# A change to a kernel

A Trainium2 kernel in Tile. Each change is traced through the code before it is run; then its result is given, and at the end why.

## The inputs

From the reference program:

~~~python
D_MODEL = 1024
BATCH = 1
SEQ = 2048
DEPTH = 2
DEC_BATCH = 8
DEC_SEQ = 8
PAST_LEN = 16384
PAGE_SIZE = 128
N_MIXERS = 2
N_A_LAYERS = (DEPTH + N_MIXERS - 1) // N_MIXERS
N_B_LAYERS = DEPTH // N_MIXERS
N_MEM = 256
X_WIDTH = D_MODEL // 4
X_HEADS = 4
X_HEAD_DIM = X_WIDTH // X_HEADS
GDN_WIDTH = 3 * D_MODEL // 4
GDN_DK = 128
GDN_DV = 128
GDN_HEADS = GDN_WIDTH // GDN_DV
QKV_WIDTH = GDN_HEADS * (2 * GDN_DK + GDN_DV)
GDN_CONV = 4
GDN_CHUNK = 64
SC_WIDTH = 3 * D_MODEL // 4
SC_CONV = 3
BRANCH_WIDTH = GDN_WIDTH + X_WIDTH
COLS_A = QKV_WIDTH + 2 * GDN_HEADS + BRANCH_WIDTH + X_WIDTH
COLS_B = 3 * SC_WIDTH + BRANCH_WIDTH + X_WIDTH
EPS = 1e-6
kernel_name = 'hybrid_gdn_shortconv_memxattn_step'
_drawn_inputs = setup_inputs
def setup_inputs(seed: int = 0) -> dict:
    key = jax.random.key(seed)
    ks = jax.random.split(key, 24)
    def nrm(k, shape, scale):
        return jax.random.normal(k, shape, jnp.float32) * scale
    dt = jnp.exp(jax.random.uniform(ks[11], (N_A_LAYERS, GDN_HEADS), jnp.float32,
                                    np.log(1e-3), np.log(1e-1)))
    return {
        'x_prompt': nrm(ks[0], (BATCH, SEQ, D_MODEL), 1.0),
        'x_sample': nrm(ks[1], (DEC_BATCH, DEC_SEQ, D_MODEL), 1.0),
        'mem_prompt': nrm(ks[2], (BATCH, N_MEM, D_MODEL), 1.0),
        'state_gdn': nrm(ks[3], (N_A_LAYERS, DEC_BATCH, GDN_HEADS, GDN_DK, GDN_DV), 0.05),
        'state_gdn_conv': nrm(ks[4], (N_A_LAYERS, DEC_BATCH, GDN_CONV - 1, QKV_WIDTH), 1.0),
        'state_sconv': nrm(ks[5], (N_B_LAYERS, DEC_BATCH, SC_CONV - 1, SC_WIDTH), 1.0),
        'cache_mem_k': nrm(ks[6], (DEPTH, DEC_BATCH, N_MEM, X_HEADS, X_HEAD_DIM), 1.0),
        'cache_mem_v': nrm(ks[7], (DEPTH, DEC_BATCH, N_MEM, X_HEADS, X_HEAD_DIM), 1.0),
        'norm_g': 1.0 + nrm(ks[8], (DEPTH, D_MODEL), 0.02),
        'w_in_a': nrm(ks[9], (N_A_LAYERS, D_MODEL, COLS_A), D_MODEL ** -0.5),
        'conv_w_a': nrm(ks[10], (N_A_LAYERS, GDN_CONV, QKV_WIDTH), GDN_CONV ** -0.5),
        'a_log': jnp.log(jax.random.uniform(ks[12], (N_A_LAYERS, GDN_HEADS), jnp.float32, 1.0, 16.0)),
        'dt_bias': dt + jnp.log(-jnp.expm1(-dt)),
        'o_norm_g': 1.0 + nrm(ks[13], (N_A_LAYERS, GDN_DV), 0.02),
        'w_in_b': nrm(ks[14], (N_B_LAYERS, D_MODEL, COLS_B), D_MODEL ** -0.5),
        'conv_w_b': nrm(ks[15], (N_B_LAYERS, SC_CONV, SC_WIDTH), SC_CONV ** -0.5),
        'mem_norm_g': 1.0 + nrm(ks[16], (D_MODEL,), 0.02),
        'w_mem_kv': nrm(ks[17], (DEPTH, D_MODEL, 2 * X_WIDTH), D_MODEL ** -0.5),
        'w_out': nrm(ks[18], (DEPTH, BRANCH_WIDTH, D_MODEL), BRANCH_WIDTH ** -0.5),
        'final_norm_g': 1.0 + nrm(ks[19], (D_MODEL,), 0.02),
    }
def setup_inputs(seed=0):
    import zlib
    import numpy as np
    out = dict(_drawn_inputs(seed))
    spreads = {}
    factors = {'o_norm_g': 3.9, 'mem_norm_g': 8.116, 'final_norm_g': 8.02, 'cache_mem_k': 3.434}
    for name, (base, spread) in spreads.items():
        noise = np.random.default_rng([zlib.crc32(name.encode()), seed]).standard_normal(out[name].shape)
        drawn = base * np.exp(spread * noise) if base else spread * noise
        out[name] = __import__('jax').numpy.asarray(drawn.astype(out[name].dtype))
    for name, factor in factors.items():
        out[name] = (out[name] * factor).astype(out[name].dtype)
    return out
~~~

## The kernel

This version passes the check below. Parts that the changes do not touch are left out, as marked.

~~~python
from contextlib import ExitStack, contextmanager
import numpy as np
import concourse.bass as bass
import concourse.tile as tile
from concourse import bass_isa, mybir
from concourse._compat import with_exitstack
from concourse.masks import make_identity
F16 = mybir.dt.float16
F32 = mybir.dt.float32
F32R = mybir.dt.float32r
I32 = mybir.dt.int32
AF = mybir.ActivationFunctionType
# ... lines 13 to 16 left out
P = 128
D = 1024
KB = 8
NT = 4
TOK = 512
NS = 64
SB = 8
HEADS = 6
NMEM = 256
NCHK = 16
EPS = 1e-6
TARGET = 13
HOP = 250.0
EXTRA = 50.0
HOPS = {("PE", "DVE"): 200.0, ("PE", "ACT"): 200.0, ("ACT", "PE"): 230.0, ("DVE", "PE"): 210.0, ("DVE", "ACT"): 150.0,
        ("DVE", "POOL"): 170.0, ("ACT", "POOL"): 170.0, ("ACT", "DVE"): 150.0, ("POOL", "DVE"): 60.0, ("POOL", "PE"): 100.0,
# ... lines 33 to 38 stand in the diff
NSTR = 2
W_FIRST = 0
W_LOW, W_HIGH, W_AHEAD = 4, 0, 3
ATT_A, MEM_A = 5, 3
ATT_B, MEM_B = 5, 3
class Flag:
    def __init__(self):
        self.on = False
        self.t = 0.0
    def ok(self):
        return self.on
class Credit:
    def __init__(self, fl, n):
        self.fl = fl
        self.n = n
        self.t = 0.0
    def get(self, k=1):
        while self.n < k or self.t > self.fl.cur.t:
            yield Need(self, k)
        self.n -= k
    def put(self, k=1, after=0.0):
        self.n += k
        self.t = self.fl.cur.t + after
class Need:
    def __init__(self, credit, k):
        self.credit, self.k = credit, k
# ... lines 65 to 69 left out
class Job:
    def __init__(self, prio, gen, t, seq, name):
        self.prio, self.gen, self.t, self.seq, self.name = prio, gen, t, seq, name
        self.eng = None
        self.ready = t
        self.on = None
def where(g):
    while g.gi_yieldfrom is not None and hasattr(g.gi_yieldfrom, "gi_frame"):
        w = g.gi_frame.f_lineno
        g = g.gi_yieldfrom
    return f"{w}>{g.gi_frame.f_lineno}"
class Flow:
# ... lines 82 to 87 stand in the diff
        j = self.cur
# ... lines 89 to 94 stand in the diff
        j = self.cur
        t, e = j.t, j.eng
        yield
        j.t, j.eng = t, e
    def urge(self, name, prio):
        for j in self.jobs:
# ... lines 101 to 103 left out
    def spawn(self, prio, gen, name=""):
        self.seq += 1
        done = Flag()
        j = Job(prio, self._wrap(gen, done), self.cur.t, self.seq, name)
        self.jobs.append(j)
        self.jobs.sort(key=lambda x: (x.prio, x.seq))
        return done
    def _wrap(self, gen, done):
        yield from gen
        self.set(done)
# ... lines 114 to 119 stand in the diff
            best, nxt = None, None
            for j in self.jobs:
                if j.on is not None:
                    if not j.on.ok():
                        continue
                    j.ready = max(j.ready, j.on.t + (HOP if isinstance(j.on, Flag) else 0.0))
                    j.on = None
                r = j.ready
                if j.prio >= 4 and j.prio < 9:
                    r = max(r, self.clk["DVE"] - 800.0, self.clk["ACT"] - 800.0, self.clk["POOL"] - 800.0)
# ... lines 130 to 132 left out
                nxt = r if nxt is None else min(nxt, r)
            if best is None:
                assert nxt is not None, "stuck: " + ", ".join(f"{j.name}:{where(j.gen)}" for j in self.jobs)
                self.clk["PE"] = nxt
# ... lines 137 to 139 left out
            best.eng = None
# ... lines 141 to 147 left out
            else:
                best.ready = best.t + (HOP if best.eng is not None else 0.0)
# ... lines 150 to 157 left out
class Eng:
    def __init__(self, fl, name, eng, in_psum):
        self._a = (fl, name, eng, in_psum)
    def __getattr__(self, fn):
        fl, name, eng, in_psum = self._a
        f = getattr(eng, fn)
        def cost(out, args, kw):
            n = count(out)
            aps = [out] + [x for x in args if is_ap(x)]
            if name == "ACT":
                own = sum(1 for k in ("scale", "bias", "accum_out") if is_ap(kw.get(k)))
# ... lines 169 to 181 left out
            if fn == "tensor_tensor":
                h = sum(1 for x in aps if x.dtype == F16)
                return 150.0 + (2.1, 1.88, 1.88, 1.66)[h] * n
            return 120.0 + {"tensor_copy": 3.3, "affine_select": 2.3, "tensor_scalar": 3.5}.get(fn, 1.0) * n
        def call(out, *args, **kw):
            fl.op(name, cost(out, args, kw))
# ... lines 188 to 196 left out
):
# ... lines 198 to 201 left out
    sp = ctx.enter_context(tc.tile_pool(name="sp", bufs=2))
    gp = ctx.enter_context(tc.tile_pool(name="gp", bufs=2))
    tp = ctx.enter_context(tc.tile_pool(name="tp", bufs=2))
# ... lines 205 to 207 left out
    ctx.enter_context(tc.manual_schedule(engines={ET.PE, ET.DVE, ET.Activation, ET.Pool, ET.SP}))
    fl = Flow()
# ... lines 210 to 212 left out
    V = Eng(fl, "DVE", nc.vector, in_psum)
    A = Eng(fl, "ACT", nc.scalar, in_psum)
    G = Eng(fl, "POOL", nc.gpsimd, in_psum)
    def mm(out, lhsT, rhs, start=True, stop=True):
# ... lines 217 to 219 left out
        fl.op("PE", 3.0 + (max(n, 64) / 2.4 if rhs.dtype == F16 else max(n, 128) / 0.6))
        nc.tensor.matmul(out, lhsT=lhsT, rhs=rhs, start=start, stop=stop)
    def tr(out, in_, ident):
        fl.op("PE", 109.0)
        nc.tensor.transpose(out, in_, ident)
    def dma(out, in_):
# ... lines 226 to 229 left out
        fl.clk["DMA"] = max(fl.clk["DMA"], t) + n / 300.0
        nc.sync.dma_start(out, in_)
        return fl.clk["DMA"] + 2000.0
    def until(t):
        return max(0.0, t - fl.cur.t)
    def wait(*flags):
        for f in flags:
            if not f.on or f.t + HOP > fl.cur.t:
                yield f
    NPC, NTMP, NW = 11, 4, 8
    pc = Credit(fl, NPC)
    tmpc = Credit(fl, NTMP)
    srawc = Credit(fl, 2)
    wrawc = Credit(fl, 2)
    whlc = Credit(fl, NW)
    ppc = Credit(fl, 2)
    gc_ = Credit(fl, 4)
    Sc = Credit(fl, 2)
    bigc = Credit(fl, 4)
    GDN = (5, 5, 3, 6, 6, 4)
    GDN0 = (2, 2, 1, 2, 2, 2)
    XO = 2
    NK1 = sum(GDN) + XO
    gdnc = kdc, vtc, uc, Mc, ddc, ulc = [Credit(fl, n) for n in GDN0]
    x1c = Credit(fl, NK1 - sum(GDN0))
    NKQ = 14
    NK2 = 4
    o4c = Credit(fl, 2)
    def const(shape, dt, name):
        return cp.tile(shape, dt, tag=name, name=name)
    def bc(ap, shape):
        return ap.to_broadcast(shape)
    def col(ap, n):
        return ap.rearrange("p (o f) -> p o f", o=1).to_broadcast([ap.shape[0], n, ap.shape[1]])
# ... lines 264 to 267 left out
    def pbank():
        return psum("pp", [P, TOK], 2, "psp")
# ... lines 270 to 273 left out
    def piece(name, w=TOK):
        return sp.tile([P, w], F32, tag="pc", name=name, bufs=NPC)
    def tmp(name, w=TOK):
        return sp.tile([P, w], F32, tag="tmp", name=name, bufs=NTMP)
    def k1(name, dt=F32):
        return gp.tile([P, 2, P], dt, tag="k1", name=name, bufs=NK1)
    def k2(name, dt=F32):
        return gp.tile([P, 4, P], dt, tag="k2", name=name, bufs=NK2)
    def kq16(name):
        return gp.tile([P, 2, P], F16, tag="kq", name=name, bufs=NKQ)
    def kh(name, bufs=2):
        return gp.tile([P, P], F32, tag=name, name=name, bufs=bufs)
    def big(name):
        return bigp.tile([P, 2, KB, TOK], F16, tag="big", name=name)
    def tiny(tag, n=4, bufs=3):
        return tp.tile([P, n], F32, tag=tag, name=tag, bufs=bufs)
    def hs_tile(name):
        return sp.tile([P, 2, KB, NS], F16, tag="hs", name=name, bufs=1)
# ... lines 292 to 305 left out
    def pow2(am, n, sc_out, inv_out):
        m = tp.tile([P, n], F32, tag="p2m", name="p2m")
        V.tensor_scalar(m, am, 1e-30, None, op0=ALU.max)
        b = tp.tile([P, n], F32, tag="p2b", name="p2b")
        V.tensor_scalar(b.bitcast(I32), m.bitcast(I32), 0x7F800000, None, op0=ALU.bitwise_and)
        V.tensor_scalar(inv_out.bitcast(I32), b.bitcast(I32), -(TARGET << 23), None, op0=ALU.add)
        V.tensor_scalar(sc_out.bitcast(I32), inv_out.bitcast(I32), -1, 254 << 23, op0=ALU.mult, op1=ALU.add)
    def absmax_all(src_col, n, name):
        am = tp.tile([P, n], F32, tag="am", name=name)
        G.partition_all_reduce(am, src_col, P, bass_isa.ReduceOp.absmax)
        return am
    def gain_scale(g, name):
        mx = tp.tile([P, 1], F32, tag="gmx", name="gmx")
        V.tensor_reduce(mx, g, axis=AX.X, op=ALU.max, apply_absolute_value=True)
        V.tensor_scalar(mx, mx, 32.0, None, op0=ALU.mult)
        am = absmax_all(mx, 1, "gam")
        sc = const([P, 1], F32, name + "_s")
        inv = const([P, 1], F32, name + "_i")
        pow2(am, 1, sc, inv)
        gs = const([P, KB], F32, name + "_g")
        V.tensor_scalar(gs, g, sc, None, op0=ALU.mult)
        return gs, inv
# ... lines 328 to 330 left out
    class W:
        def __init__(self, ap, inv_h, ncols=P):
            self.ap, self.inv_h, self.ncols = ap, inv_h, ncols
            self.ready = Flag()
        def free(self):
            whlc.put()
    def prep(w, raw):
        n = w.ncols
        mx = tp.tile([P, 1], F32, tag="wmx", name="wmx")
        V.tensor_reduce(mx, raw, axis=AX.XY, op=ALU.max, apply_absolute_value=True)
        yield
        am = absmax_all(mx, 1, "wam")
        sc = tp.tile([P, 1], F32, tag="wsc", name="wsc")
        w.inv = tp.tile([P, 1], F32, tag="winv", name="winv", bufs=9)
        yield
        pow2(am, 1, sc, w.inv)
        if w.inv_h is not None:
            w.isc = tp.tile([P, 1], F32, tag="wisc", name="wisc", bufs=9)
# ... lines 349 to 368 left out
    class Mem:
        def __init__(self, u):
            self.u = u
            self.ncols = P
            self.ap = mem_d[:, :, u * P:(u + 1) * P]
            self.ready = Flag()
        def free(self):
            whlc.put()
# ... lines 377 to 387 left out
    def use(w):
        asked[0] = max(asked[0], w.at + 1)
        fl.urge("weights", urgency())
        yield from wait(w.ready)
    def weights(ws):
# ... lines 393 to 402 left out
        for i, w in enumerate(ws):
# ... lines 404 to 407 left out
            if isinstance(w, Mem):
                yield from wait(fl.spawn(2, mem_norm(w, raw), "mem"))
# ... lines 410 to 417 left out
    WA = [[W(wa_d[i], inv0) for i in gr] for gr in groupsA]
    WB = [[W(wb_d[i], inv1) for i in gr] for gr in groupsB]
    WO = [[W(wo_d[l, k], None) for k in range(KB)] for l in range(2)]
# ... lines 421 to 424 left out
    for l, (Wl, att, at) in enumerate(((WA, ATT_A, MEM_A), (WB, ATT_B, MEM_B))):
# ... lines 426 to 435 left out
    def proj(ps, w, H, every=1):
        for k in range(KB):
            mm(ps, w.t[:, 0, k], H[:, 0, k], start=k == 0, stop=False)
            mm(ps, w.t[:, 0, k], H[:, 1, k], start=False, stop=False)
            mm(ps, w.t[:, 1, k], H[:, 0, k], start=False, stop=k == KB - 1)
            if k % every == every - 1 and k < KB - 1:
                yield 0
# ... lines 443 to 486 left out
    def norm_split(X, flags, N, gs, get_H, summer=None, free=None, tm=None):
# ... lines 488 to 490 left out
        H = yield from get_H()
# ... lines 492 to 504 left out
        yield from wait(*[fl.spawn(fl.cur.prio, strand(i), "norm") for i in range(NSTR)])
        gc_.put()
    H = [None] * (NT + 1)
    Hf = [Flag() for _ in range(NT + 1)]
# ... lines 509 to 537 left out
    def xs_norm():
        yield from wait(Hf[XS_AFTER])
# ... lines 540 to 548 left out
        H[NT] = hs_cur[0]
# ... lines 550 to 554 left out
    def kv_proj(l):
# ... lines 556 to 580 left out
        v_ = tmp("vf").rearrange("p (z f) -> p z f", z=2)
# ... lines 582 to 627 left out
    def make_masks():
# ... lines 629 to 631 left out
        V.tensor_scalar(identK, ident, MS, None, op0=ALU.mult)
# ... lines 633 to 642 left out
        prev = ident
        for li in range(6):
# ... lines 645 to 653 left out
            prev = cur
# ... lines 655 to 661 left out
    cwa = const([P, 18, 4], F32, "cwa")
    cwb = const([P, 6, 3], F32, "cwb")
    og = const([P, 1], F32, "og")
# ... lines 665 to 673 left out
        V.tensor_scalar(cwa, cwa, 0.5, None, op0=ALU.mult)
# ... lines 675 to 684 left out
    tab_ok = [Flag() for _ in range(NT + 1)]
    ea = const([P, HEADS], F32, "ea")
    def tables(t, small_done):
# ... lines 688 to 691 left out
        yield from wait(Hf[t])
# ... lines 693 to 726 left out
        V.tensor_tensor(za, za, z, op=ALU.min)
# ... lines 728 to 732 left out
        V.tensor_scalar(e1, e1, 1.0, None, op0=ALU.add)
        V.reciprocal(bt, e1)
        u1 = tmpt("u1")
        V.tensor_scalar(u1, y1, 1.0, None, op0=ALU.add)
# ... lines 737 to 743 left out
        V.tensor_tensor(l1, l1, um, op=ALU.mult)
        V.tensor_scalar(u1, u1, 1.0, None, op0=ALU.is_equal)
        V.tensor_tensor(l1, l1, u1, op=ALU.add)
        V.tensor_tensor(l1, l1, y1, op=ALU.mult)
        V.tensor_scalar(z, z, 0.0, None, op0=ALU.max)
        V.tensor_tensor(l1, l1, z, op=ALU.add)
        V.tensor_tensor(gt, l1, col(ea, n_c), op=ALU.mult)
# ... lines 751 to 755 left out
        if sample:
            G.memset(Gc, 0.0)
            G.memset(Gt, 0.0)
            gm8 = tp.tile([NS, HEADS, SB], F32, tag="gm8", name="gm8", bufs=1)
            for h in range(HEADS):
                V.tensor_scalar(gm8[:, h], bsel, g[:NS, 0, h:h + 1], None, op0=ALU.mult)
        yield
        yield from gc_.get()
        ps = gbank("psG")
        if sample:
            mm(ps[:NS, 2, 0:6], triU8, g[:NS, 0])
            mm(ps[:NS, 2, 8:14], bd8[:NS, :NS], g[:NS, 0])
            mm(ps[:, 3, :HEADS * SB], ones[:NS, :], gm8.rearrange("p h b -> p (h b)"))
# ... lines 769 to 775 left out
        else:
            V.tensor_copy(Gc[:NS, 0], ps[:NS, 2, 0:6])
            V.tensor_copy(Gt[:NS, 0], ps[:NS, 2, 8:14])
            A.activation(eGls.rearrange("p h b -> p (h b)"), ps[:, 3, :HEADS * SB], AF.Exp)
# ... lines 780 to 782 left out
        V.tensor_tensor(Gt, Gt, Gc, op=ALU.subtract)
# ... lines 784 to 786 left out
        x1c.put(2)
    br_sp = [dp.tile([NT, KB, P, TOK], F32, tag=f"br{l}", name=f"br_sp{l}") for l in range(2)]
    brs_sp = [dp.tile([P, KB, NS], F32, tag=f"brs{l}", name=f"brs_sp{l}") for l in range(2)]
    x1_sp = dp.tile([NT, P, KB, TOK], F32, tag="x1", name="x1_sp")
    x1s_sp = dp.tile([P, KB, NS], F32, tag="x1s", name="x1s_sp")
    mxbr = [const([P, NT + 1, KB], F32, f"mxbr{l}") for l in range(2)]
    br_ok = [[[Flag() for _ in range(KB)] for _ in range(NT + 1)] for _ in range(2)]
    wgsc = Credit(fl, 4)
    def finish_br(l, t, blk, br):
        V.tensor_reduce(mxbr[l][:, t, blk:blk + 1], br, axis=AX.X, op=ALU.max, apply_absolute_value=True)
        dma(br_sp[l][t, blk] if t < NT else brs_sp[l][:, blk], br)
        fl.set(br_ok[l][t][blk], 2500.0)
        (pc if t < NT else wgsc).put(1, 2500.0)
    def half_isc(w):
        hi = tp.tile([P, 1], F32, tag="hisc", name="hisc", bufs=4)
        V.tensor_scalar(hi, w.isc, 0.5, None, op0=ALU.mult)
        return hi
    def gate_evac(ps, hisc, wg, N):
        A.activation(wg, ps[:, :N], AF.Tanh, scale=hisc)
        yield
        V.scalar_tensor_tensor(wg, wg, 1.0, ps[:, :N], op0=ALU.add, op1=ALU.mult)
        ppc.put()
    def gate(w, hisc, Ht, N):
        if N == TOK:
            yield from pc.get()
            wg = piece("wg")
        else:
            yield from wgsc.get()
            wg = sp.tile([P, N], F32, tag="wgs", name="wgs", bufs=4)
        yield from use(w)
        yield from ppc.get()
        ps = pbank()
        yield from proj(ps[:, :N], w, Ht)
        done = fl.spawn(0, gate_evac(ps, hisc, wg, N), "gate")
        return wg, done
    def evac(ps, dst):
        A.activation(dst[:, 0], ps, AF.Copy, scale=2.0 ** -QK)
        yield
        V.scalar_tensor_tensor(dst[:, 1], ps, 2.0 ** -QK, dst[:, 0], op0=ALU.mult, op1=ALU.subtract)
        ppc.put()
        yield 0
    def attn_chunk(l, c, xq, sa, ov, wgs, need, last, t):
        yield from wait(*need)
        cs = slice(c * P, (c + 1) * P)
        sm = tiny("asm")
        yield from gc_.get(2)
        psa = [gbank("psc").rearrange("p (z c) f -> p z (c f)", z=2) for _ in range(2)]
        for p in range(2):
            for a in range(2):
                r = slice(64 * a, 64 * a + 64)
                kv = KV[l][0]
                mm(psa[a][:, p], xq[p][r, 0, cs], kv[r, 0, p], start=True, stop=False)
# ... lines 839 to 845 stand in the diff
            V.scalar_tensor_tensor(mx, mx, -1.0, sa, op0=ALU.mult, op1=ALU.mult)
            mxs.append(mx)
        yield from Sc.get()
        bank = sbank("po")
        po = bank[:, 0:2].rearrange("p c (h f) -> p (c h) f", h=2)
        px = bank[:, 2:4]
        for a in range(2):
            yield from Mc.get(2)
            pe = [half("ape") for _ in range(2)]
            for p in range(2):
                A.activation(pe[p], psa[a][:, p], AF.Exp, scale=sa[:, p:p + 1], bias=mxs[a][:, p:p + 1],
# ... lines 857 to 864 left out
            Mc.put(2)
            yield
            yield from Mc.get(2)
            ph, pl = [gp.tile([P, 4, P], F16, tag="k1", name="apT", bufs=NK1) for _ in range(2)]
# ... lines 869 to 873 left out
            for p in range(2):
                hd = 2 * p + a
                ds = slice(hd * 64, hd * 64 + 64)
                for m in range(2):
                    vv = KV[l][1][:, :, m, ds]
                    mm(po[:, hd], ph[:, 2 * p + m], vv[:, 0], start=m == 0, stop=False)
                    mm(po[:, hd], ph[:, 2 * p + m], vv[:, 1], start=False, stop=False)
                    mm(po[:, hd], pl[:, 2 * p + m], vv[:, 0], start=False, stop=m == 1)
            Mc.put(2)
        rs = tiny("ars", bufs=2)
# ... lines 884 to 892 left out
        yield
        for p in range(2):
            V.scalar_tensor_tensor(wgs[p][:, cs], px[:, p], ov[:, p:p + 1], wgs[p][:, cs], op0=ALU.mult, op1=ALU.mult)
        Sc.put()
        if last:
# ... lines 898 to 904 stand in the diff
        yield from o4c.get()
        yield from gc_.get()
        sT = k2("sT").rearrange("p (z c) f -> p z (c f)", z=2)
        psT = gbank("psT").rearrange("p c f -> p (c f)").rearrange("p (m b q f) -> p m b q f", m=2, b=SB, q=2)
        for q in range(4):
# ... lines 910 to 931 left out
        mx = tiny("smx", 2, bufs=2)
        V.tensor_reduce(mx, pR.rearrange("p (z m) f -> p z (m f)", z=2), axis=AX.X, op=ALU.max)
        V.tensor_scalar(mx, mx, -0.125, None, op0=ALU.mult)
        sm = tiny("ssm", 2, bufs=2)
# ... lines 936 to 987 left out
    def attn_group(l, ws, Hs, Hfs, kv_done):
        for w in ws[2:]:
            yield from use(w)
        with fl.aside():
            hscs = [half_isc(ws[2]), half_isc(ws[3])]
        sa, ov = [const([P, 2], F32, f"{nm}{l}") for nm in ("sa", "ov")]
        def scales():
            yield from wait(kv_done)
            for p in range(2):
                yield from wait(ws[p].ready)
                V.scalar_tensor_tensor(sa[:, p:p + 1], ws[p].isc, 0.125 * 4.0 ** QK, kisc[l][:, p:p + 1], op0=ALU.mult, op1=ALU.mult)
                V.tensor_tensor(ov[:, p:p + 1], hscs[p], visc[l][:, p:p + 1], op=ALU.mult)
        scaled = fl.spawn(2, scales(), "scales")
        chunks = []
        for t in range(NT):
            yield from wait(Hfs[t])
            xq, need = [], [scaled]
            for p in range(2):
                yield from pc.get()
                xq.append(sp.tile([P, 2, TOK], F16, tag="pc", name="xq", bufs=NPC))
                yield from ppc.get()
                ps = pbank()
                yield from proj(ps, ws[p], Hs[t])
                need.append(fl.spawn(3, evac(ps, xq[p]), "xq"))
            wgs = []
            for p in range(2):
                wg, d = yield from gate(ws[2 + p], hscs[p], Hs[t], TOK)
# ... lines 1015 to 1021 stand in the diff
                bigc.put()
        yield from wait(Hfs[NT])
        yield from xoc.get()
        xbd = k1("xbd").rearrange("p z f -> p (z f)").rearrange("p (b q f) -> p b q f", b=SB, q=2)
        with fl.aside():
            G.memset(xbd, 0.0)
        need = [kv_done] + chunks[-1:]
        for p in range(2):
            yield from ppc.get()
            ps = pbank()
            yield from proj(ps[:, :NS], ws[p], Hs[NT])
            def ev(ps=ps, p=p):
                pv = ps[:, :NS].rearrange("p (b s) -> p b s", s=8)
                for a in range(2):
                    r = slice(64 * a, 64 * a + 64)
                    A.activation(xbd[r, :, p, 8 * a:8 * a + 8], pv[r], AF.Copy, scale=ws[p].isc[r])
                ppc.put()
                yield 0
            need.append(fl.spawn(3, ev(), "xbd"))
        wgs = []
        for p in range(2):
            wg, d = yield from gate(ws[2 + p], hscs[p], Hs[NT], NS)
            wgs.append(wg)
            need.append(d)
        for w in ws:
            w.free()
        return fl.spawn(2, attn_sample(l, xbd, wgs, hscs, need), "attn_s")
    gcp = const([P, 18, 3], F32, "gcp")
    def conv_silu(blk, ps, w, cw, t, prev, halo, dst):
        if t < NT:
            yield from tmpc.get()
            acc = tmp("cacc")
            A.activation(acc, ps, AF.Copy, scale=cw[:, 3:4])
            yield
            for j in (2, 1, 0):
                o = 3 - j
                V.scalar_tensor_tensor(acc[:, o:], ps[:, :TOK - o], cw[:, j:j + 1], acc[:, o:], op0=ALU.mult, op1=ALU.add)
                if prev is not None:
                    V.scalar_tensor_tensor(acc[:, :o], prev[:, j:], cw[:, j:j + 1], acc[:, :o], op0=ALU.mult, op1=ALU.add)
                yield 0
            V.tensor_copy(halo, ps[:, TOK - 3:])
            ppc.put()
            if t == NT - 1:
                V.tensor_scalar(gcp[:, blk], halo, w.isc, None, op0=ALU.mult)
        else:
            yield from srawc.get()
            raw = sp.tile([P, SB, 11], F32, tag="raws", name="raws", bufs=2)
            dma(raw[:, :, 0:3], gc_d[:, blk])
            A.activation(raw[:, :, 3:], ps[:, :NS].rearrange("p (b s) -> p b s", s=8), AF.Copy, scale=w.isc)
            ppc.put()
            yield 3000.0
            dma(gcs_o[:, blk], raw[:, :, 8:11])
            acc = sp.tile([P, SB, 8], F32, tag="caccs", name="caccs", bufs=2)
            tap = lambda j: raw[:, :, j:j + 8]
            A.activation(acc, tap(0), AF.Copy, scale=cwa[:, blk, 0:1])
            yield
            for j in range(1, 4):
                yield 0
                V.scalar_tensor_tensor(acc, tap(j), cwa[:, blk, j:j + 1], acc, op0=ALU.mult, op1=ALU.add)
            acc = acc.rearrange("p b s -> p (b s)")
        yield
        A.activation(dst, acc, AF.Tanh)
        yield
        V.scalar_tensor_tensor(dst, dst, 1.0, acc, op0=ALU.add, op1=ALU.mult)
        (tmpc if t < NT else srawc).put()
    def rows(x, n, C):
        return x[:n, :n].rearrange("p (o f) -> p o f", o=1).to_broadcast([n, C, n])
    class Item:
        def __init__(self, h, t, kt, qt, v):
            self.h, self.t, self.k, self.q, self.v = h, t, kt, qt, v
            self.C = C = 4 if t < NT else 1
            self.n = P if t < NT else NS
            self.hc = min(C, 2)
            self.nh = C // self.hc
            self.c0 = 1 + 4 * t if t < NT else 0
            self.cs = [slice(c * self.n, (c + 1) * self.n) for c in range(C)]
            for nm in ("kd", "vt", "aq", "u", "M", "dd"):
                setattr(self, nm, [None] * self.nh)
            for nm in ("M_ok", "kd_ok", "vt_ok", "aq_ok", "u_ok", "rinv_ok", "D_ok"):
                setattr(self, nm, [Flag() for _ in range(self.nh)])
            self.rq_ok = Flag()
        def at(self, x, c):
            return x[c // self.hc][:, c % self.hc]
    def wy_decay(it):
        n, hc, h = it.n, it.hc, it.h
        yield from ddc.get(it.nh)
        for i in range(it.nh):
            c0 = it.c0 + i * hc
            gm = [kq16("gm") for _ in range(2)]
            for w in range(2):
                gv = ghl[:n, w, c0:c0 + hc, h].rearrange("p (c o) -> p c o", o=1)
                G.tensor_tensor(gm[w][:n, :hc, :n], rows(sLh, n, hc), bc(gv, [n, hc, n]), op=ALU.mult)
            yield
            yield from gc_.get()
            pd = gbank("pd")
            mm(pd[:n, :hc, :n], identh[:n, :n], rows(negm if n == P else negm8, n, hc), start=True, stop=False)
            for z in range(hc):
                mm(pd[:n, z, :n], gm[0][:n, z, :n], triUh[:n, :n], start=False, stop=False)
                mm(pd[:n, z, :n], gm[1][:n, z, :n], triUh[:n, :n], start=False, stop=z == hc - 1)
            it.dd[i] = k1("dd")
            yield
            A.activation(it.dd[i][:n, :hc, :n], pd[:n, :hc, :n], AF.Exp, scale=1.0 / GS)
            gc_.put()
            fl.set(it.D_ok[i])
    def wy_k(it, ready):
        n, hc, h, C, c0 = it.n, it.hc, it.h, it.C, it.c0
        sse, rk = tiny("sse"), tiny("rk")
        it.b, it.rinv = tiny("bb", bufs=5), tiny("rinv")
# ... lines 1130 to 1174 left out
    def wy_q(it, ready):
        n, hc, h, C = it.n, it.hc, it.h, it.C
        ssq = tiny("ssq")
        it.rq = tiny("rq", bufs=5)
        yield from wait(ready)
        yield from gc_.get()
        pq = gbank("pqt")
        for c in range(C):
            tr(pq[:n, c], it.q[:, it.cs[c]], ident)
        yield
        jk = kh("jk", 1)
        for c in range(C):
            A.activation(jk[:n], pq[:n, c], AF.Square, accum_out=ssq[:n, c:c + 1])
        gc_.put()
        yield
        V.tensor_scalar(ssq[:n, :C], ssq[:n, :C], EPS, None, op0=ALU.add)
        yield
        with fl.aside():
            G.tensor_tensor(it.rq[:n, :C], ssq[:n, :C], mhalf[:n, :C], op=ALU.pow)
            fl.set(it.rq_ok)
        idc = rows(ident, n, hc)
        for i in range(it.nh):
            yield from wait(it.M_ok[i])
            with fl.aside():
                G.tensor_tensor(it.dd[i][:n, :hc, :n], it.dd[i][:n, :hc, :n], idc, op=ALU.add)
        yield from gc_.get()
        pqk = gbank("pqk")
        for c in range(C):
            mm(pqk[:n, c, :n], it.k[:, it.cs[c]], it.q[:, it.cs[c]])
        yield 900.0
        for i in range(it.nh):
            it.aq[i] = it.dd[i]
            V.tensor_tensor(it.aq[i][:n, :hc, :n], pqk[:n, i * hc:(i + 1) * hc, :n], it.dd[i][:n, :hc, :n], op=ALU.mult)
            fl.set(it.aq_ok[i])
        gc_.put()
    def wy_v(it, ready):
        n, hc, C = it.n, it.hc, it.C
        yield from wait(ready, it.rinv_ok[0])
        yield from vtc.get(it.nh)
        yield from gc_.get()
        pv = gbank("pv")
        for c in range(C):
            tr(pv[:n, c], it.v[:, it.cs[c]], ident)
        if it.t < NT:
            pc.put()
        yield
        for i in range(it.nh):
            it.vt[i] = k1("vt")
            for z in range(hc):
                c = i * hc + z
                A.activation(it.vt[i][:n, z], pv[:n, c], AF.Copy, scale=it.rinv[:n, c:c + 1])
            fl.set(it.vt_ok[i])
        gc_.put()
    def wy_inv(it, i):
# ... lines 1229 to 1251 left out
        fl.cur.eng = "PE"
# ... lines 1253 to 1328 left out
        it.u[i] = k1("u1")
# ... lines 1330 to 1334 left out
    def scan(it, prev, tail_args):
        h = it.h
        yield from wait(*prev)
# ... lines 1338 to 1392 left out
        fl.spawn(3, head_tail(it, o4, sso, *tail_args), "tail")
    def head_tail(it, o4, sso, wg, ogh, gate_done):
        C, n, h, t = it.C, it.n, it.h, it.t
        yield from wait(it.rq_ok)
        m = tp.tile([P, 4], F32, tag="hm", name="hm")
# ... lines 1398 to 1400 left out
        r = tp.tile([P, 4], F32, tag="hr", name="hr")
# ... lines 1402 to 1417 left out
        N = C * n
        src = po.rearrange("p c f -> p (c f)")[:, :N]
        V.scalar_tensor_tensor(wg, src, ogh, wg, op0=ALU.mult, op1=ALU.mult)
        gc_.put()
        yield 0
        finish_br(0, t, h, wg)
    def scan_sample(it, kq, prev, tail_args):
        n, c, h = NS, 0, it.h
        yield from wait(*prev)
# ... lines 1427 to 1431 left out
        ps = sbank("psS")
        pcv = ps[:, 0].rearrange("p (z f) -> p z f", z=2)
        for b in range(SB):
            bs = slice(b * 8, b * 8 + 8)
            mm(pcv[:, :, bs], S0[:, b], kq[:, :, bs])
# ... lines 1437 to 1460 left out
        sso = tiny("sso")
# ... lines 1462 to 1464 left out
        fl.spawn(3, head_tail(it, o4, sso, *tail_args), "tail_s")
# ... lines 1466 to 1478 left out
                V.scalar_tensor_tensor(S0[:, bb], S0[:, bb], eGls[:, h, bb:bb + 1], pS[:, b], op0=ALU.mult, op1=ALU.add)
            Sc.put()
            yield
        dma(sgs_o[h], S0)
        for cr in (kdc, vtc, ddc, uc):
# ... lines 1484 to 1545 stand in the diff
    scp = const([P, 6, 2], F32, "scp")
    scs = sci
    def mul_evac(ps, dst, scale):
        A.activation(dst, ps, AF.Copy, scale=scale)
        ppc.put()
        yield 0
    def sconv_mix(j, t, cg, psx, wx, prev, nh, cg_done, x_free, accs):
        yield from wait(cg_done)
        if t < NT:
            yield from pc.get()
            raw = piece("raw")
            V.scalar_tensor_tensor(raw, psx, wx.isc, cg, op0=ALU.mult, op1=ALU.mult)
            ppc.put()
# ... lines 1559 to 1563 left out
            G.tensor_copy(nh, raw[:, TOK - 2:])
            yield
            for i in (1, 0):
                o = 2 - i
                V.scalar_tensor_tensor(acc[:, o:], raw[:, :TOK - o], cwb[:, j, i:i + 1], acc[:, o:], op0=ALU.mult, op1=ALU.add)
                if prev is not None:
                    V.scalar_tensor_tensor(acc[:, :o], prev[:, i:], cwb[:, j, i:i + 1], acc[:, :o], op0=ALU.mult, op1=ALU.add)
                yield 0
            pc.put()
        else:
            yield from srawc.get()
            raw = sp.tile([P, SB, 11], F32, tag="raws", name="raws", bufs=2)
            G.tensor_copy(raw[:, :, 0:2], sci[:, j])
            V.scalar_tensor_tensor(raw[:, :, 2:10], psx[:, :NS].rearrange("p (b s) -> p b s", s=8), wx.isc,
                                   cg.rearrange("p (b s) -> p b s", s=8), op0=ALU.mult, op1=ALU.mult)
            ppc.put()
            x_free()
            G.tensor_copy(scs[:, j], raw[:, :, 8:10])
            acc = sp.tile([P, SB, 8], F32, tag="caccs", name="caccs", bufs=2)
# ... lines 1583 to 1590 left out
        accs.append(acc)
    def sconv_out(j, t, psb, wb, hisc, wg, accs, need):
        yield from wait(need[0])
        acc = accs[0]
        N = acc.shape[1]
        V.scalar_tensor_tensor(acc, psb[:, :N], wb.isc, acc, op0=ALU.mult, op1=ALU.mult)
        ppc.put()
        yield from wait(need[1])
        V.scalar_tensor_tensor(wg[0], acc, hisc, wg[0], op0=ALU.mult, op1=ALU.mult)
        (tmpc if t < NT else srawc).put()
        yield 0
        finish_br(1, t, j, wg[0])
    def sconv_group(j, ws):
        wc, wx, wb, wg_ = ws
        hisc = None
        prev = None
        for t in range(NT + 1):
            N = TOK if t < NT else NS
            yield from wait(H1f[t])
            yield from use(wc)
            yield from ppc.get()
            ps = pbank()
            yield from proj(ps[:, :N], wc, H1[t])
# ... lines 1614 to 1617 left out
            else:
                cg = sp.tile([P, NS], F32, tag="vs", name="cgs", bufs=2)
                fr = lambda: None
            d = fl.spawn(4, mul_evac(ps[:, :N], cg, wc.isc), "cg")
            yield from use(wx)
            yield from ppc.get()
            ps = pbank()
            yield from proj(ps[:, :N], wx, H1[t])
            nh = None
            if t < NT:
                nh = scp[:, j] if t == NT - 1 else tp.tile([P, 2], F32, tag="halo2", name="halo2")
            accs = []
            mixed = fl.spawn(4, sconv_mix(j, t, cg, ps, wx, prev, nh, d, fr, accs), "mix")
            prev = nh
            yield from use(wb)
            yield from ppc.get()
            ps = pbank()
            yield from proj(ps[:, :N], wb, H1[t])
            wgl = []
            gd = Flag()
            yield from use(wg_)
            if hisc is None:
                with fl.aside():
                    hisc = half_isc(wg_)
            fl.spawn(4, sconv_out(j, t, ps, wb, hisc, wgl, accs, (mixed, gd)), "sout")
            wg, d2 = yield from gate(wg_, hisc, H1[t], N)
# ... lines 1644 to 1653 left out
    def hl_job(l, t, out):
# ... lines 1655 to 1658 left out
        V.tensor_reduce(am, am8, axis=AX.X, op=ALU.max)
        sc = tp.tile([P, 1], F32, tag="bsc", name="bsc")
        inv = tp.tile([P, 1], F32, tag="binv", name="binv", bufs=4)
# ... lines 1662 to 1706 left out
    def out_group(l, src, src_s, consume):
        ws = WO[l]
# ... lines 1709 to 1712 left out
        for i, (t, cs) in enumerate(units):
            N = cs.stop - cs.start
            yield from wait(ready[l][t])
            fl.set(started[l][t])
            hl, inv = hl_of[l][t][0]
# ... lines 1718 to 1722 left out
            isc8 = tp.tile([P, KB], F32, tag="isc8", name="isc8", bufs=3)
            fl.spawn(4, consume(t, cs, xt, fs), "norm")
            for k in range(KB):
                w = ws[k]
                yield from use(w)
                with fl.aside():
                    V.tensor_tensor(isc8[:, k:k + 1], w.inv, inv, op=ALU.mult)
                if N == TOK:
                    yield from pc.get()
                    xo = piece("xo")
                    landed = dma(xo, src[t, :, k])
                elif t < NT:
                    yield from x1c.get()
# ... lines 1736 to 1739 left out
                xt.append(xo)
                yield from ppc.get()
                ps = pbank()
                yield from proj(ps[:, :N], w, hl[:, :, :, cs])
                if i + 1 == len(units):
                    w.free()
                def ev(ps=ps, xo=xo, k=k, t=t, N=N, isc8=isc8, landed=landed, fs=fs):
                    yield until(landed)
                    V.scalar_tensor_tensor(xo, ps[:, :N], isc8[:, k:k + 1], xo, op0=ALU.mult, op1=ALU.add)
                    ppc.put()
# ... lines 1750 to 1754 left out
                fl.spawn(3, ev(), "xo")
            if t < NT and cs.stop == TOK:
                bigc.put()
            elif t == NT and l == 0:
# ... lines 1759 to 1762 left out
                fl.spawn(3, st(), "x1s")
    H1 = [None] * (NT + 1)
    H1f = [Flag() for _ in range(NT + 1)]
    def next_norm(t, cs, xt, fs):
        def get_H():
            if t < NT:
                yield from bigc.get()
# ... lines 1770 to 1773 left out
        yield from norm_split(xt, fs, TOK if t < NT else NS, gs1, get_H, G, pc.put if t < NT else None)
        if t == NT:
            pc.put()
        fl.set(H1f[t])
    def final(t, cs, xt, fs):
        N = cs.stop - cs.start
        rb = yield from row_scale(xt, fs, N, G, (tmpc0, tmp0))
        for k in range(KB):
# ... lines 1782 to 1784 left out
            if t < NT:
                (pc if N == TOK else x1c).put()
# ... lines 1787 to 1790 left out
        if t == NT:
            pc.put()
# ... lines 1793 to 1797 left out
    def small():
        d = fl.spawn(3, small_loads(), "small")
# ... lines 1800 to 1803 left out
        def tables_job():
            for t in range(NT + 1):
                yield from tables(t, d)
                fl.set(tab_ok[t])
        fl.spawn(3, masks_job(), "masks")
        fl.spawn(3, tables_job(), "tables")
        yield 0
    def main():
        for h in range(HEADS):
            if h == HEADS - 1:
# ... lines 1814 to 1822 stand in the diff
            if ATT_A == HEADS:
# ... lines 1824 to 1837 stand in the diff
    for t in range(NT):
        for u in range(2):
# ... lines 1840 to 1845 stand in the diff
    fl.spawn(3, xs_norm(), "xs")
    fl.spawn(3, small(), "small")
# ... lines 1848 to 1853 stand in the diff
    ("sgp", (HEADS, P, P)),
    ("gcp", (P, 18, 3)),
    ("scp", (P, 6, 2)),
    ("kp", (2, P, 2, NMEM)),
    ("vp", (2, 2, P, 2 * P)),
    ("sgs", (HEADS, P, SB, P)),
# ... lines 1860 to 1862 left out
def _layout(i):
    a = {k: np.asarray(v) for k, v in i.items()}
# ... lines 1865 to 1875 left out
    out = {
        "x": a["x_prompt"][0].reshape(NT, TOK, KB, P).transpose(0, 3, 2, 1),
        "xs": a["x_sample"].reshape(NS, KB, P).transpose(2, 1, 0),
# ... lines 1879 to 1887 left out
        "cwa": a["conv_w_a"][0].reshape(4, 18, P).transpose(2, 1, 0),
        "al": rows(a["a_log"][0]),
        "dtb": rows(a["dt_bias"][0]),
        "og": a["o_norm_g"][0].reshape(P, 1),
# ... lines 1892 to 1898 left out
    return {k: np.ascontiguousarray(v) for k, v in out.items()}
def _unlayout(r):
    y = r["y"].transpose(0, 3, 2, 1).reshape(1, NT * TOK, D)
    ys = r["ys"].transpose(2, 1, 0).reshape(SB, 8, D)
    sgp = r["sgp"].reshape(1, 1, HEADS, P, P)
# ... lines 1904 to 1907 left out
    sgs = r["sgs"].transpose(2, 0, 1, 3).reshape(1, SB, HEADS, P, P)
# ... lines 1909 to 1911 left out
def kernel(**inputs):
# ... lines 1913 to 1916 left out
    for name, a in _layout(inputs).items():
        arrays["in_" + name] = a
        args.append(nc.dram_tensor("in_" + name, a.shape, mybir.dt.from_np(a.dtype), kind="ExternalInput").ap())
    for name, shape in _OUTS:
        args.append(nc.dram_tensor("out_" + name, shape, F32, kind="ExternalOutput").ap())
# ... lines 1922 to 1925 left out
~~~

## The check

Each version is built for the chip and then run in the instruction-level simulator with its race detector on. The run must end, and the outputs must be finite and agree with the reference within bounds. A version can fail by a data race, a semaphore race, a deadlock, NaN or inf, wrong values, a read of memory that it has not written, or a refusal by the build. The simulator fills memory that was never written with NaN and refuses most reads of bytes that still belong to an earlier tile. Tile gives a tile its slot at its first write; tiles of one tag take their slots in the order in which the code first writes them, while other ready work may be reordered; a deadlock over slots is found when the kernel is built.

## Change 1, to the kernel above

~~~diff
--- before.py
+++ after.py
@@ -33,6 +33,8 @@
         ("POOL", "ACT"): 100.0, ("PE", "POOL"): 200.0}
 MS = 4096.0
 GS = 64.0
+ATN = 2
+PAIRS = [(0, 0), (0, 1), (1, 0), (1, 1), (0, 2), (0, 3), (0, 4), (1, 2), (1, 3), (1, 4)]
 XS_AFTER = 0
 XV = 4
 HLP = 3
@@ -82,6 +84,8 @@
     def __init__(self):
         self.clk = {"PE": 0.0, "DVE": 0.0, "ACT": 0.0, "POOL": 0.0, "DMA": 0.0}
         self.jobs = []
+        self.busy = {}
+        self.marks = []
         self.seq = 0
         self.cur = Job(0, None, 0.0, 0, "top")
     def op(self, eng, cost):
@@ -89,6 +93,7 @@
         t = j.t if j.eng in (None, eng) else j.t + HOPS[j.eng, eng] + EXTRA
         start = max(self.clk[eng], t)
         self.clk[eng] = j.t = start + cost
+        self.busy[eng] = self.busy.get(eng, 0) + cost
         j.eng = eng
     @contextmanager
     def aside(self):
@@ -114,6 +119,8 @@
     def set(self, flag, after=0.0):
         flag.on = True
         flag.t = self.cur.t + after
+    def mark(self, n):
+        self.marks.append((n, round(self.clk['PE'] / 1000), round((self.clk['PE'] - self.busy['PE']) / 1000)))
     def run(self):
         while self.jobs:
             now = self.clk["PE"]
@@ -839,7 +846,9 @@
                 mm(psa[a][:, p], xq[p][r, 0, cs], kv[r, 1, p], start=False, stop=False)
                 mm(psa[a][:, p], xq[p][r, 1, cs], kv[r, 0, p], start=False, stop=True)
         yield
-        mxs, pes = [], []
+        if last:
+            pc.put(2)
+        mxs = []
         for a in range(2):
             mx = tiny("amx", 2, bufs=4)
             V.tensor_reduce(mx, psa[a], axis=AX.X, op=ALU.max)
@@ -898,7 +907,6 @@
             for p in range(2):
                 yield 0
                 finish_br(l, t, 6 + p, wgs[p])
-            pc.put(2)
     xoc = Credit(fl, XO)
     def attn_sample(l, xbd, wgs, hscs, need):
         yield from wait(*need)
@@ -1015,7 +1023,7 @@
                 wgs.append(wg)
                 need.append(d)
             for c in range(4):
-                prior = chunks[-2:-1]
+                prior = chunks[-ATN:1 - ATN]
                 chunks.append(fl.spawn(2, attn_chunk(l, c, xq, sa, ov, wgs, need + prior + (chunks[-1:] if c == 3 else []), c == 3, t),
                                        "attn"))
             if (ATT_A, ATT_B)[l] == HEADS:
@@ -1484,62 +1492,68 @@
             cr.put()
         wrawc.put(1, 2500.0)
     items = []
-    def head_group(h, ws):
-        wk, wq, wv, wg_ = ws
-        hisc = ogh = None
-        halo = [None, None, None]
-        cws = []
-        for t in range(NT + 1):
-            yield from wait(Hf[t])
-            if t < NT:
-                yield from pc.get(3)
-                kt_, qt_, v_ = piece("kt"), piece("qt"), piece("v")
+    class Head:
+        def __init__(self, h):
+            self.h, self.ws = h, WA[1 + h]
+            self.halo = [None, None, None]
+            self.cws = []
+            self.prev = []
+    heads = [Head(h) for h in range(HEADS)]
+    def head_tile(hd, t):
+        h, halo, cws = hd.h, hd.halo, hd.cws
+        wk, wq, wv, wg_ = hd.ws
+        yield from wait(Hf[t])
+        if t < NT:
+            yield from pc.get(3)
+            kt_, qt_, v_ = piece("kt"), piece("qt"), piece("v")
+        else:
+            kq = sp.tile([P, 2, NS], F32, tag="kqs", name="kqs", bufs=2)
+            kt_, qt_ = kq[:, 0], kq[:, 1]
+            v_ = sp.tile([P, NS], F32, tag="vs", name="vs", bufs=2)
+        it = Item(h, t, kt_, qt_, v_)
+        start = [tab_ok[t]]
+        dn = []
+        for i, (blk, w, dst) in enumerate(((6 + h, wk, kt_), (h, wq, qt_), (12 + h, wv, v_))):
+            yield from use(w)
+            yield from ppc.get()
+            ps = pbank()
+            yield from proj(ps[:, :TOK if t < NT else NS], w, H[t])
+            if t == NT:
+                w.free()
+            if t == 0:
+                cw = tp.tile([P, 4], F32, tag="cws", name="cws", bufs=4)
+                with fl.aside():
+                    V.tensor_scalar(cw, cwa[:, blk], w.isc, None, op0=ALU.mult)
+                cws.append(cw)
+            nh = tp.tile([P, 3], F32, tag="halo", name="halo", bufs=5)
+            dn.append(fl.spawn(0, conv_silu(blk, ps, w, cws[i], t, halo[i], nh, dst), f"conv{i}"))
+            halo[i] = nh
+            if i == 0:
+                fl.spawn(3, chain(start, wy_decay(it)), "decay")
+                fl.spawn(3, chain(start, wy_k(it, dn[0])), "wy_k")
+                for z in range(it.nh):
+                    fl.spawn(1, wy_inv(it, z), f"inv{z}")
+            elif i == 1:
+                fl.spawn(3, chain(start, wy_q(it, dn[1])), "wy_q")
             else:
-                kq = sp.tile([P, 2, NS], F32, tag="kqs", name="kqs", bufs=2)
-                kt_, qt_ = kq[:, 0], kq[:, 1]
-                v_ = sp.tile([P, NS], F32, tag="vs", name="vs", bufs=2)
-            it = Item(h, t, kt_, qt_, v_)
-            start = [tab_ok[t]]
-            dn = []
-            for i, (blk, w, dst) in enumerate(((6 + h, wk, kt_), (h, wq, qt_), (12 + h, wv, v_))):
-                yield from use(w)
-                yield from ppc.get()
-                ps = pbank()
-                yield from proj(ps[:, :TOK if t < NT else NS], w, H[t])
-                if t == NT:
-                    w.free()
-                if t == 0:
-                    cw = tp.tile([P, 4], F32, tag="cws", name="cws", bufs=4)
-                    with fl.aside():
-                        V.tensor_scalar(cw, cwa[:, blk], w.isc, None, op0=ALU.mult)
-                    cws.append(cw)
-                nh = tp.tile([P, 3], F32, tag="halo", name="halo", bufs=5)
-                dn.append(fl.spawn(0, conv_silu(blk, ps, w, cws[i], t, halo[i], nh, dst), f"conv{i}"))
-                halo[i] = nh
-                if i == 0:
-                    fl.spawn(3, chain(start, wy_decay(it)), "decay")
-                    fl.spawn(3, chain(start, wy_k(it, dn[0])), "wy_k")
-                    for z in range(it.nh):
-                        fl.spawn(1, wy_inv(it, z), f"inv{z}")
-                elif i == 1:
-                    fl.spawn(3, chain(start, wy_q(it, dn[1])), "wy_q")
-                else:
-                    fl.spawn(3, chain(start, wy_v(it, dn[2])), "wy_v")
-            yield from use(wg_)
-            if hisc is None:
-                with fl.aside():
-                    hisc = half_isc(wg_)
-                    ogh = tiny("ogh", 1)
-                    V.tensor_tensor(ogh, og, hisc, op=ALU.mult)
-            wg, gd = yield from gate(wg_, hisc, H[t], TOK if t < NT else NS)
-            if t == NT:
-                wg_.free()
-            ta = (wg, ogh, gd)
-            prev = [items[-1].scan_done] if 0 < t < NT else []
-            if h == HEADS - 1 and t < NT and ATT_A < HEADS:
-                bigc.put()
-            it.scan_done = fl.spawn(0, scan(it, prev, ta) if t < NT else scan_sample(it, kq, prev, ta), "scan")
-            items.append(it)
+                fl.spawn(3, chain(start, wy_v(it, dn[2])), "wy_v")
+        yield from use(wg_)
+        if t == 0:
+            with fl.aside():
+                hd.hisc = half_isc(wg_)
+                hd.ogh = tiny("ogh", 1)
+                V.tensor_tensor(hd.ogh, og, hd.hisc, op=ALU.mult)
+        wg, gd = yield from gate(wg_, hd.hisc, H[t], TOK if t < NT else NS)
+        if t == NT:
+            wg_.free()
+        ta = (wg, hd.ogh, gd)
+        prev = hd.prev if t < NT else []
+        if h == HEADS - 1 and t < NT and ATT_A < HEADS:
+            bigc.put()
+        it.scan_done = fl.spawn(0, scan(it, prev, ta) if t < NT else scan_sample(it, kq, prev, ta), "scan")
+        if t < NT:
+            hd.prev = [it.scan_done]
+        items.append(it)
     def chain(flags, gen):
         yield from wait(*flags)
         yield from gen
@@ -1814,9 +1828,11 @@
                 fl.spawn(HLP, hl_all(0), "hl")
             if h == ATT_A:
                 yield from attn_group(0, WA[0], H, Hf, kv_done[0])
-            yield from head_group(h, WA[1 + h])
+            for hh, t in PAIRS if h == 0 else [] if h == 1 and len(PAIRS) > NT + 1 else [(h, t) for t in range(NT + 1)]:
+                yield from head_tile(heads[hh], t)
+            fl.mark(f'h{h}')
         def store_gcp():
-            yield from wait(items[-2].scan_done)
+            yield from wait(heads[-1].prev[0])
             dma(gcp_o, gcp)
         fl.spawn(3, store_gcp(), "gcp")
         for _ in range(1):
@@ -1824,14 +1840,18 @@
                 yield from attn_group(0, WA[0], H, Hf, kv_done[0])
         yield from out_group(0, x_d, xs_d, next_norm)
         for j in range(HEADS):
+            if j == 0:
+                fl.mark('outA')
             if j == HEADS - 1:
                 fl.spawn(HLP, hl_all(1), "hl")
             if j == ATT_B:
                 yield from attn_group(1, WB[0], H1, H1f, kv_done[1])
             yield from sconv_group(j, WB[1 + j])
+            fl.mark(f's{j}')
         if ATT_B == HEADS:
             yield from attn_group(1, WB[0], H1, H1f, kv_done[1])
         yield from out_group(1, x1_sp, x1s_sp, final)
+        fl.mark('outB')
         dma(scp_o, scp)
         dma(scs_o, scs)
     fl.spawn(W_FIRST, weights(order), "weights")
@@ -1840,6 +1860,7 @@
             fl.spawn(3, x_unit(t, u), "x")
     def room():
         yield from wait(*tab_ok)
+        fl.mark('room')
         for c, a, b in zip(gdnc, GDN, GDN0):
             c.put(a - b)
     fl.spawn(3, room(), "room")
@@ -1848,6 +1869,9 @@
     fl.spawn(3, kv_job(), "kv")
     fl.spawn(9, main(), "main")
     fl.run()
+    print("marks", fl.marks)
+    print("busy", {k: round(v / 1000) for k, v in fl.busy.items()})
+    print("flow", {k: round(v / 1000) for k, v in fl.clk.items()})
 _OUTS = [
     ("y", (NT, P, KB, TOK)),
     ("ys", (P, KB, NS)),
~~~

### Trace

**1. The hunks, in order.**
- Constants `ATN = 2` and `PAIRS`: the order of (head, tile) for the first two heads.
- `Flow`: `busy`, `marks`, `mark`. Host-side bookkeeping.
- `attn_chunk`: `pc.put(2)` moves up, behind the score matmuls. The list `pes` is dropped.
- `attn_group`: `prior = chunks[-ATN:1 - ATN]`.
- `head_group` becomes the class `Head` plus `head_tile(hd, t)`. Weights, `halo`, `cws`, `hisc`, `ogh` and `prev` are kept per head. Tags touched by the interleave include `cws` (bufs=4), `halo` (bufs=5), `hisc` (bufs=4), `ogh` (bufs=3), `pc`, `kqs`, `vs`, and the weight slots.
- `main`: `PAIRS` is walked at h == 0, h == 1 does nothing, and later heads run alone. `store_gcp` waits on `heads[-1].prev[0]`.
- Marks in `main` and `room`, and prints after `fl.run()`.

**2. Bookkeeping.** `mark` reads `self.busy['PE']`. Could the key be missing? The first marks come from `room`, after all `tab_ok`, and from `main`, after head tiles. `tables` calls `mm` before its flag is set, and `mm` calls `fl.op("PE", ...)`. The key exists. Priorities and clocks are unchanged by it.

**3. The slice.** With ATN = 2, `chunks[-ATN:1 - ATN]` is `chunks[-2:-1]`, the old text. Closed.

**4. The early `pc.put(2)`.** Does a chunk still have to read `xq` after the credit returns? For c == 3 the needs are `need`, `prior` = chunk 1, and `chunks[-1:]` = chunk 2. Chunk 2 in turn waited on chunk 0, so all three siblings are complete. Chunk 3 emits its own reads, `xq[p][r, 0, cs]` and `xq[p][r, 1, cs]` for both p and both a, before the `yield` that precedes the put. No later printed line reads `xq`. The `wgs` tiles keep their own credits, returned in `finish_br`. Two new `piece` tiles can therefore be emitted after the last printed reader of the old ones, and their slot wait is on earlier instructions. Closed for the printed lines. Whether `pes` is named in the left-out lines of that loop cannot be seen.

**5. The weights.** `PAIRS` = (0,0), (0,1), (1,0), (1,1), (0,2), (0,3), (0,4), (1,2), (1,3), (1,4). Head 1 calls `use(wk)` while head 0 holds its four weights. Is there room? `NW = 8` and the two heads need 4 + 4 = 8. The construction of `order` is left out. With `MEM_A = 3` and `ATT_A = 5`, nothing printed puts another group before head 1. Exactly full, and not shown to fail.

**6. The scan dependency.** Was `prev` the same head's last scan? Before, it was `items[-1].scan_done`; in the new order `items[-1]` at (0,2) would be head 1's tile. The new `hd.prev` gives (0,2) the scan of (0,1), and (1,2) the scan of (1,1). The wait is right per head. How the state tile itself is found and how many slots its tag has lies in left-out lines of `scan`. `store_gcp` waits on head 5's t = 3 scan, since `prev` is not updated at t = NT. That is the scan `items[-2]` named before. Closed.

**7. Tag `cws`, bufs=4.** The allocation and first write are:

`cw = tp.tile([P, 4], F32, tag="cws", name="cws", bufs=4)`
`V.tensor_scalar(cw, cwa[:, blk], w.isc, None, op0=ALU.mult)`, under `if t == 0`.

The readers are in `conv_silu` for t < NT: `A.activation(acc, ps, AF.Copy, scale=cw[:, 3:4])` and the DVE ops with `cw[:, j:j + 1]`. Each head therefore writes three such tiles at t = 0 and reads all three through t = 3.

Old order: head 0 writes #1 to #3. They are last read by the convolutions of t = 3. A whole t = 4 tile follows, then head 1 writes #4 to #6. Peak need fits four slots.

New order:
- (0,0): writes #1, #2, #3. Three slots used.
- (0,1): reads #1 to #3, writes none.
- (1,0), i = 0: writes #4. Four slots used.
- (1,0), i = 1: writes #5. Slots are held by #1, #2, #3 (head 0) and #4 (head 1).

Could one of #1 to #3 be released before #5? Their later readers are the convolutions of (0,2) and (0,3). `main` runs `head_tile` generators in sequence with `yield from`, so these readers are spawned only after (1,0) and (1,1) have ended. #4 is read in (1,0) to (1,3), so it is not free either.

The kernel uses `tc.manual_schedule` for PE, DVE, Activation, Pool and SP, so emission order stands on each queue. #5's first write is a DVE instruction waiting for a slot. The readers that would release a slot include `V.scalar_tensor_tensor(... cw[:, j:j + 1] ...)` of (0,2) and (0,3), which stand behind it on DVE. `tc.manual_schedule` keeps the emitted order on DVE, so those readers cannot pass the waiting write. The cycle closes on itself.

**8. Does a credit or another mechanism prevent it?** `cws` has no `Credit`. The `Flow` simulation does not model its slots, so `fl.run()` emits everything without noticing. The slot cycle is left to the build.

Could it be corruption instead? A slot is reused only after its tile's accessors are done, so #5 does not overwrite #1; it waits.

**9. Tag `halo`, bufs=5.** `conv_silu` writes `halo` with `V.tensor_copy(halo, ps[:, TOK - 3:])`, and the next tile of the same head reads it as `prev`. After (0,1), head 0 has three halos that (0,2) will read. (1,0) makes three more, which (1,1) will read. That is 6 live against 5 slots. The third halo of (1,0) has nowhere to go until (1,1) or (0,2) has read, which is emitted later. A second cycle of the same kind, met just after #5.

**10. The other per-head tiles.** `hisc` has 4 slots and two heads need 2. `ogh` has 3 slots and two heads need 2. `kqs` and `vs` have 2 slots each and are written at (0,4) and (1,4), with a gap of three tiles between. None of these exceeds its count.

**11. Weighing.** The `cws` overflow is certain on every schedule that keeps the emitted order: six tiles alive across (1,0) to (0,3) with four slots, and the releasing readers behind the waiting write on DVE. The `halo` overflow follows. Both are slot deadlocks, found when the kernel is built, before any values exist. The moved `pc.put(2)` and the weight slots add nothing earlier. The forecast is a deadlock at the second `cws` write of head 1, tile 0.

Verdict before the run: it deadlocks (chance of passing: 3 in 100).

### Result

The version deadlocked.

~~~text
DeadlockException: Deadlock detected!
Tile cws_1902 (needed by I-1903, InstTensorScalarPtr from kernel.py::195) is waiting for a slot of tag 'cws' (without tag= or offset=, a tile's tag is its name) of pool 'tp' (bufs=4); all of that tag's slots are held by cws_1792, cws_627, cws_819, cws_899.
If the tiles on a line above must be live at the same time, raise bufs= for their tag or give some of them another tag.
  line 1946, in kernel: with tile.TileContext(nc) as tc:
~~~

## Trying a fix

Step 7 found it: `cws_627`, `cws_819` and `cws_899` are head 0's, `cws_1792` is head 1's first, and `cws_1902` is the fifth for bufs=4. Step 9 has the same slip in `halo`. Both tags need six live slots; PAIRS must stay.

~~~diff
--- before.py
+++ after.py
@@ -1522,9 +1522,9 @@
                 w.free()
             if t == 0:
-                cw = tp.tile([P, 4], F32, tag="cws", name="cws", bufs=4)
+                cw = tp.tile([P, 4], F32, tag="cws", name="cws", bufs=7)
                 with fl.aside():
                     V.tensor_scalar(cw, cwa[:, blk], w.isc, None, op0=ALU.mult)
                 cws.append(cw)
-            nh = tp.tile([P, 3], F32, tag="halo", name="halo", bufs=5)
+            nh = tp.tile([P, 3], F32, tag="halo", name="halo", bufs=8)
             dn.append(fl.spawn(0, conv_silu(blk, ps, w, cws[i], t, halo[i], nh, dst), f"conv{i}"))
             halo[i] = nh
~~~

Seven `cws` slots hold both heads' six tiles and one spare; eight `halo` slots hold six chains and the two spares of the old count. Each later write then follows the emitted readers that release a slot. The six added slots are a few bytes per partition each, so space is a small risk. The greater one is the state tile in the left-out lines of `scan`, which two interleaved heads may overfill. Chance of passing: 84 in 100.

The patched version passed the check.

The run confirms that the patch cures the fault: the build finds a slot for each tile and the outputs pass, though the patched version was not run on a chip. The interleave stays whole, and only space is given up. The run does not show that the `halo` count alone would have failed, nor that the spare slots in either tag are needed. The state tile that the forecast feared in left-out lines raised no fault.

## Why change 1 failed

A tile's first write needs a free slot of its tag, and a slot is freed by the last use of its tile. If all slots are held and each slot's last use stands behind the waiting write, on the same queue or through other waits, the build finds a deadlock. The slot rule comes from the message and the check's text; that the readers stand behind the write comes from the emitted order, which `tc.manual_schedule` keeps. Before the change, head-by-head order protected `cws`: one head's readers were emitted before the next head's writes.

On a chip. The build stops while the instructions are being ordered, so no program exists and nothing reaches a chip.

On a chip. The build stops while the instructions are being ordered, so no program exists and nothing reaches a chip.

The trace in hindsight. The forecast was right. Step 7 decided it, down to the tile that waits.

Step 10 is false where it says "with a gap of three tiles between". In `PAIRS`, (0,4) and (1,4) have two tiles between them, (1,2) and (1,3). The conclusion stands.

Step 9's count of `halo` was never run alone; the patched version raises both tags together.

The exception names the `with tile.TileContext(nc) as tc:` line, not an error inside `fl.run()`, and the patched version passes. That settles step 2's `busy['PE']` key and step 5's weight credits, which rested on the left-out `order`. Steps 4 and 6 also rested on left-out lines, and the passing run shows no fault there. Step 8's view that `Flow` does not model `cws` slots is borne out.

To carry over. When a change interleaves loops that used to run one after the other, recount for each tag the tiles that live across iterations of both loops, against its `bufs`, above all tags that no `Credit` guards. Then check whether the readers that would free a slot are emitted behind the write that waits for it.
